# A change to a kernel

A Trainium2 kernel in raw Bass. Each change is traced through the code before it is run; then its result is given, and at the end why.

## The inputs

From the reference program:

~~~python
D_MODEL = 1024
BATCH = 1
SEQ = 256
DEPTH = 2
D_MIX = D_MODEL
GROUP_W = D_MIX // 4
HEAD_DIM = 64
GLA_HEADS = GROUP_W // HEAD_DIM
GLA_GATE_RANK = 16
GLA_GATE_NORMALIZER = 16.0
GLA_CHUNK = 64
FOX_HEADS = GROUP_W // HEAD_DIM
FOX_BLOCK = 128
SSM_HEADS = GROUP_W // HEAD_DIM
SSM_HEAD_DIM = HEAD_DIM
SSM_GROUPS = 2
SSM_STATE = 128
SSM_CONV = 4
SSM_CHUNK = 128
SSM_XBC = GROUP_W + 2 * SSM_GROUPS * SSM_STATE
SC_GROUPS = 4
SC_CONV = 3
D_FF = 2816
EPS = 1e-6
GLA_COLS = 4 * GROUP_W + GLA_GATE_RANK
FOX_COLS = 3 * GROUP_W + FOX_HEADS
SSM_COLS = GROUP_W + SSM_XBC + SSM_HEADS
SC_COLS = 3 * GROUP_W
IN_COLS = GLA_COLS + FOX_COLS + SSM_COLS + SC_COLS
NSA_HEADS = 8
NSA_KV_HEADS = 2
NSA_GROUP = NSA_HEADS // NSA_KV_HEADS
MOBA_HEADS = 8
MIX_WIDTH = (NSA_HEADS + MOBA_HEADS) * HEAD_DIM
ROT_DIM = HEAD_DIM // 4
ROPE_THETA = 500000.0
CMP_LEN = 32
CMP_STRIDE = 16
CMP_HIDDEN = 256
SLC_BLOCK = 64
SLC_TOPN = 16
WINDOW = 512
MOBA_BLOCK = 256
MOBA_TOPK = 3
def setup_inputs(seed=0):
    out = dict(first_inputs(seed))
    for name, value in second_inputs(seed + 1).items():
        if name != "x":
            out[name + "_2"] = value
    return out
def setup_inputs(seed=0):
    import zlib
    import numpy as np
    out = dict(_drawn_inputs(seed))
    spreads = {}
    factors = {'ffn1_norm': 3.231,
     'gla_b_gate': 3.86,
     'gla_norm': 8.0,
     'fox_b_forget': 2.673,
     'fox_q_norm': 6.02,
     'fox_k_norm': 7.46,
     'fox_out_norm': 4.628,
     'ssm_conv_b': 3.214,
     'ssm_norm': 4.972,
     'sc_out_norm': 5.037,
     'ffn2_norm': 5.89,
     'norm_ffn1_2': 8.0,
     'norm_mix_2': 8.0,
     'pos_ck_2': 8.0,
     'pos_cv_2': 18.985,
     'norm_ffn2_2': 8.0,
     'norm_final_2': 7.847}
    for name, (base, spread) in spreads.items():
        noise = np.random.default_rng([zlib.crc32(name.encode()), seed]).standard_normal(out[name].shape)
        drawn = base * np.exp(spread * noise) if base else spread * noise
        out[name] = jnp.asarray(drawn.astype(out[name].dtype))
    for name, factor in factors.items():
        out[name] = (out[name] * factor).astype(out[name].dtype)
    return out
~~~

## The kernel

This version passes the check below. Parts that the changes do not touch are left out, as marked.

~~~python
from contextlib import ExitStack
import numpy as np
import concourse.bass as bass
from concourse import mybir
F32 = mybir.dt.float32
F32R = mybir.dt.float32r
I32 = mybir.dt.int32
ALU = mybir.AluOpType
ACT = mybir.ActivationFunctionType
AX = mybir.AxisListType.X
P = 128
SEQ, D, FF, DEPTH = 256, 1024, 2816, 2
NT = SEQ // P
KD = D // P
# ... lines 15 to 24 left out
WO_SLOTS = KD
# ... lines 26 to 38 left out
XBC1, XBC2, XBC0, ROWS, ZG, GG, FQ, FK, GQ, GK, FV, GV, DC, DV, DB = range(CHUNKS1 // 2)
# ... lines 40 to 51 left out
KSW, Q0, KVC, GATES, VSW, Q1, M0, MV0, M1, M2, M3, CK, MV1, CV = range(14)
FIRST = {KSW: 0, Q0: 2, KVC: 4, GATES: 6, VSW: 7, Q1: 9, M0: 11, MV0: 13, M1: 15, M2: 17, M3: 19, CK: 21, MV1: 25, CV: 27}
# ... lines 54 to 57 left out
IP_BANK = {KSW: 6, Q0: 4, KVC: 5, GATES: 6, VSW: 5, Q1: 6, M0: 5, MV0: 6, M1: 5, M2: 6, M3: 5, CK: 6, MV1: 5, CV: 0}
ROPE_AT = {LAST[m] + 1 + (m == KSW): m for m in ROPED}
NEIGHBOURS = [i + 8 if i < 8 else i - 8 if i < 16 else i for i in range(32)]
TAKEN = {6: (KVC,), 7: (Q0, GATES), 9: (VSW,), 11: (Q1,), 15: (MV0,), 27: (MV1,)}
# ... lines 62 to 89 left out
PAR1, PAR1_W = columns([("convw", 24), ("convb", 6), ("scw", 6), ("skip", 2), ("rbias", 1), ("ralog", 1), ("gbg", 2),
                        ("fqg", 1), ("fkg", 1), ("gup", GW), ("ygain", KD)])
PAR2, PAR2_W = columns([("posk", NCT), ("posv", NCT), ("ck2", 4 * HD), ("cv2", 2 * HD)])
class Turns:
    def __init__(self):
        self.of, self.count, self.fulls = {}, [0] * 8, [0] * 8
    def add(self, name, bank, by_slot=None, times=1):
        self.of[name] = (bank, self.count[bank], self.fulls[bank], by_slot)
        self.count[bank] += times
        self.fulls[bank] += by_slot is None
def norm_turns(t, w):
    for j in range(KD // 2):
        t.add(("norm", w, j), j)
# ... lines 103 to 132 left out
        for name, bank in AFTER1.get(c, ()):
# ... lines 134 to 158 left out
        for at, name, bank in ((GATES_TURNED, "gatesT", 7), (HID0_TURNED, ("hidT", 0), 7), (KC_DONE, "kc", 7), (CMP_SCORED, "cmp_st", 7), (CMP_BACK, "cmp_s", 2),
                               (CMP_TURNED, "cmp_pt", 2), (HID1_TURNED, ("hidT", 1), 1), (VC_DONE, "vc", 0),
                               (CMP_WEIGHED, ("cmp_o", 0), 2), (CMP_WEIGHED, ("cmp_o", 1), 3)):
# ... lines 162 to 168 left out
class Layer:
    def __init__(self, l, blk):
# ... lines 171 to 175 left out
        self.deep = l + blk * DEPTH
        self.each = self.deep + 1
# ... lines 178 to 197 left out
def build(nc, x_d, w_d, gain_d, last_gain_d, par1_d, par2_d, con_d, out_d):
    with ExitStack() as ctx:
# ... lines 200 to 208 left out
        turned = sb("turned", [P, KD, 2, SEQ], F32R)
        thi, tlo = turned[:, :, 0, :], turned[:, :, 1, :]
        gain = sb("gain", [P, 3 * KD])
# ... lines 212 to 227 left out
        bank = [twin[b // 2][:, (b % 2) * 512:(b % 2 + 1) * 512] for b in range(8)]
# ... lines 229 to 267 left out
        s_raw = [sem(f"raw_loaded{i}") for i in range(RING)]
        hi_done = sem("hi_done")
        split_done = sem("split_done")
        slot_used = sem("slot_used")
        bank_full = [sem(f"bank_full{b}") for b in range(8)]
        bank_read = [sem(f"bank_read{b}") for b in range(8)]
        sq_done = sem("sq_done")
        ones_set = sem("ones_set")
        thi_done = sem("thi_done")
        lower_done, summed, rooted_done = sem("lower_done"), sem("summed"), sem("rooted_done")
        sg_done = sem("sg_done")
        hf_done = sem("hf_done")
        hhi_done = sem("hhi_done")
        act_own, dve_own = sem("act_own"), sem("dve_own")
        sm_max = sem("sm_max")
        events = {}
        def ev(name):
            if name not in events:
                events[name] = sem(name)
            return events[name]
        def wait_full(eng, L, name):
            b, _, _, by_slot = L.turns.of[name]
            if by_slot is None:
                eng.wait_ge(bank_full[b], L.fulls(name) + 1)
            else:
                eng.wait_ge(slot_used, L.slot0 + (by_slot + 1 + RING))
        def wait_drained(eng, L, name):
            b, k = L.bank(name)
            eng.wait_ge(bank_read[b], k + 2)
        def claim(pe, L, name):
            b, k = L.bank(name)
            pe.wait_ge(bank_read[b], k + 1)
            return bank[b]
        def updated(eng, L, w, T, half):
            if w == 0:
                b, k = L.bank(("R", 0) if (T, half) == (NT - 1, 1) else ("acc", 0, T, half))
                eng.wait_ge(bank_read[b], k + 1)
            else:
                wait_drained(eng, L, ("acc", 0, T, half) if w == 1 else ("wo", T, half))
        def ffn_slot(L, w):
# ... lines 308 to 315 stand in the diff
        def gain_of(L, w, k):
            return gain[:, w * KD + k:w * KD + k + 1]
        def psum(L, name):
            return bank[L.bank(name)[0]]
        def full(L, name, ins):
            ins.then_inc(bank_full[L.bank(name)[0]], 1)
        def drained(L, name, ins):
            ins.then_inc(bank_read[L.bank(name)[0]], 1)
        class Own:
            def __init__(self, eng, done):
                self.eng, self.done, self.n = eng, done, 0
            def step(self, ins):
                self.n += 1
                ins.then_inc(self.done, 1)
            def wait(self):
                self.eng.wait_ge(self.done, self.n)
            def link(self, ins):
                self.step(ins)
                self.wait()
        def probs_of(p, h):
            at = (p % 3 * 2 + h) * 384
            return m2("P", 2304)[:, at:at + 384]
        def roped_of(m):
            if m == KSW:
                return m2("kr", 512)
            if m in (Q0, Q1):
                c = (m == Q1) * 512
                return m2("qr", 1024)[:, c:c + 512]
            c = [M0, M1, M2, M3].index(m) * 512
            return m2("mr", 2048)[:, c:c + 512]
        y_sum = xs[:].rearrange("p t n -> p (t n)")[:, 0:1024]
        last_gain = mix[:, SPARE:SPARE + D]
        layers = [Layer(l, blk) for blk in range(2) for l in range(DEPTH)]
        behind = dict(zip(range(len(layers)), layers[1:]))
        block = ctx.enter_context(nc.Block())
        @block.sync
        def _(sp):
            def snap(value):
                return value if isinstance(value, int) else sp.snap(value)
            def load(L, n, i=0):
# ... lines 356 to 358 left out
                if last in L.whole:
                    free = snap(L.slot0 + (last + 1 + RING))
                    sp.wait_ge(slot_used, free)
# ... lines 362 to 365 left out
            def layer(l, blk):
                L = Layer(l, blk)
                mixer = MIX2 if blk else MIX1
                begun = L.deep == 0
# ... lines 370 to 380 left out
                sp.wait_ge(slot_used, done)
# ... lines 382 to 388 left out
                if L.deep == 2 * DEPTH - 1:
                    mixed = snap(L.slot0 + FFN_SLOTS + mixer + RING)
                    sp.wait_ge(slot_used, mixed)
                    sp.dma_start(last_gain, last_gain_d).then_inc(s_par, 16)
                row = snap(L.deep + 1)
                b, k = L.bank(("norm", 2, KD // 2 - 1))
                used = snap(k + 2)
                sp.wait_ge(bank_read[b], used)
                sp.dma_start(gain[:], gain_d[bass.ds(row, 1)].rearrange("a p n -> (a p) n")).then_inc(s_gain, 16)
            def last_uses(place):
                return (sum(p % RING == place for p in positions(MIX1)) + sum(p % RING == place for p in positions(MIX2))) * DEPTH
            for blk in range(2):
                for l in range(DEPTH):
                    layer(l, blk)
            for at, T in enumerate(reversed(range(NT))):
                for half in range(2):
                    cols = slice(half * 512, half * 512 + 512)
                    sp.wait_ge(ev(("left_ready", "right_ready")[half]), at + 1)
                    sp.dma_start(out_d[:, T, cols], xs[:, T, cols]).then_inc(s_out, 16)
            sp.wait_ge(s_out, 2 * NT * 16)
            sp.wait_ge(s_gain, 16 * (2 * DEPTH + 1))
            for place in range(RING):
                sp.wait_ge(s_raw[place], 16 * last_uses(place))
        @block.gpsimd
        def _(pool):
            def split_lo(L, n, i=0):
                place, _ = L.raw_use(n)
                pool.wait_ge(hi_done, L.splits(n) - RING + RING * i)
                nc.gpsimd.tensor_tensor(wlo[:, place, :], raw[:, place, :], whi[:, place, :].bitcast(F32), ALU.subtract).then_inc(split_done, 1)
            pool.sem_inc(split_done, RING)
            for L in layers:
                mixer = MIX2 if L.blk else MIX1
                with pool.Fori(0, FFN_SLOTS // RING) as i:
                    for n in range(RING):
                        split_lo(L, n, i)
                for n in range(FFN_SLOTS, FFN_SLOTS + mixer):
                    if n not in L.whole:
                        split_lo(L, n)
                with pool.Fori(0, FFN_SLOTS // RING) as i:
                    for n in range(RING):
                        split_lo(L, FFN_SLOTS + mixer + n, i)
        @block.tensor
        def _(pe):
            def wait_slot(L, n, i=0):
                pe.wait_ge(split_done, L.splits(n) + RING * i)
            def fm_part(L, n, out, ks, w, start, stop, ready=None, wide=False):
# ... lines 435 to 442 stand in the diff
                    else:
                        pe.matmul(out[:, 0:SEQ], hi, both[:, 0, :], start=start and k == 0, stop=False, skip_group_check=True)
                        pe.matmul(out[:, 0:SEQ], hi, both[:, 1, :], start=False, stop=False, skip_group_check=True)
                    mm = pe.matmul(out[:, 0:SEQ], lo, both[:, 0, :], start=False, stop=stop and k == KD - 1, skip_group_check=True)
                return mm
            def fm_tile(L, n, out, i=0, w=0, ready=None, midway=None, wide=False):
                wait_slot(L, n, i)
                fm_part(L, n, out, range(KD // 2), w, True, False, ready, wide)
                if midway is not None:
# ... lines 452 to 458 stand in the diff
                x_turned(L, w, 1)
                wait_slot(L, n + 1)
                fm_part(L, n + 1, second, low, w, wide, False, None, wide)
                fm_part(L, n, first, high, w, False, True, ready, wide).then_inc(slot_used, 1)
                fm_part(L, n + 1, second, high, w, False, True, None, wide).then_inc(slot_used, 1)
            def root_spread(L, w, name):
                out = claim(pe, L, name)
                pe.wait_ge(ev("root_ready"), 3 * L.deep + w + 1)
                for T in range(NT):
                    mm = pe.matmul(out[:, T * P:(T + 1) * P], stat[:, T:T + 1].to_broadcast([P, P]), ident, start=(T == 0), stop=True,
                                   skip_group_check=True)
                full(L, name, mm)
            def tm_half(L, n, out, T):
                if T == 0:
                    wait_slot(L, n)
                    wait_slot(L, n + 1)
                for k in range(KD):
                    r, c = L.pos[n + k // 4] % RING, (k % 4) * GW
                    hi, lo = whi[:, r, c:c + GW], wlo[:, r, c:c + GW]
                    ahi, alo = thi[:, k, T * P:(T + 1) * P], tlo[:, k, T * P:(T + 1) * P]
                    o = out[:, T * GW:(T + 1) * GW]
                    pe.matmul(o, ahi, hi, start=(k == 0), stop=False)
                    pe.matmul(o, alo, hi, start=False, stop=False)
                    mm = pe.matmul(o, ahi, lo, start=False, stop=(k == KD - 1))
                    if T == NT - 1 and k % 4 == 3:
                        mm.then_inc(slot_used, 1)
            def tm_pair(L, n, out):
                for T in range(NT):
                    tm_half(L, n, out, T)
            def acc_part(L, n, ahi, alo, acc, half, T, first, last):
                r = L.pos[n] % RING
                o = (claim(pe, L, acc(T, half)) if first else psum(L, acc(T, half)))[:]
                hi, lo = whi[:, r, half * 512:(half + 1) * 512], wlo[:, r, half * 512:(half + 1) * 512]
                pe.matmul(o, ahi[:, T * P:(T + 1) * P], hi, start=first, stop=False)
                pe.matmul(o, alo[:, T * P:(T + 1) * P], hi, start=False, stop=False)
                mm = pe.matmul(o, ahi[:, T * P:(T + 1) * P], lo, start=False, stop=last)
                if last and (T, half) != (NT - 1, 1):
                    full(L, acc(T, half), mm)
                return mm
            def acc_slot(L, n, ahi, alo, acc, first=False, i=0):
                wait_slot(L, n, i)
                for half in range(2):
                    for T in range(NT):
                        mm = acc_part(L, n, ahi, alo, acc, half, T, first, False)
                mm.then_inc(slot_used, 1)
            def tail(L, slots, acc, next_norm):
                last = slots[-1][0]
                for half in range(2):
                    for n, ahi, alo, inputs_ready in slots:
# ... lines 508 to 512 left out
                        if half == 1:
                            mm.then_inc(slot_used, 1)
                            if n == slots[0][0]:
                                x_turned(*next_norm, 0)
            def last_tail(L, slots, acc):
# ... lines 518 to 523 left out
                for half in range(2):
                    for n, ahi, alo, _ in slots:
                        mm = acc_part(L, n, ahi, alo, acc, half, NT - 1, False, n == last)
                        if half == 1:
                            mm.then_inc(slot_used, 1)
            def x_turned(L, w, half):
                if L.deep + w == 0:
# ... lines 531 to 533 left out
                outs = [claim(pe, L, ("norm", w, j)) for j in (2 * half, 2 * half + 1)]
                for j, out in zip((2 * half, 2 * half + 1), outs):
# ... lines 536 to 539 left out
                    full(L, ("norm", w, j), mm)
            def ffn(L, f, next_norm):
                base = f * (FFN_SLOTS + (MIX2 if L.blk else MIX1))
                steps0 = (2 * L.deep + f) * STEPS
                accs = lambda T, half: ("acc", f, T, half)
                def gate_up(n, s, turn, i=0, midway=None, wide=True):
                    b, k = L.bank(("up", f, s))
                    pe.wait_ge(bank_read[b], k + turn + 1)
                    fm_tile(L, base + n, bank[2 * s], i, 2 * f, midway=midway, wide=wide)
                    fm_tile(L, base + n + 1, bank[2 * s + 1], i, 2 * f, wide=wide)
# ... lines 550 to 552 left out
                def down(n, step, i=0, first=False):
                    h_ready(step, i)
                    c = (step % 2) * SEQ
                    acc_slot(L, base + n, hhi[:, c:c + SEQ], hlo[:, c:c + SEQ], accs, first, i)
                head(L, 2 * f, base, bank[0], bank[1], wide=True)
                gate_up(2, 1, 0, midway=lambda: root_spread(L, 2 * f, ("R", f)))
                down(4, 0, first=True)
                with pe.Fori(0, STEPS // 2 - 2) as i:
                    gate_up(5, 0, i + 1, i)
                    down(7, 1, i)
                    gate_up(8, 1, i + 1, i)
                    down(10, 2, i)
                gate_up(FFN_SLOTS - 7, 0, STEPS // 2 - 1)
                gate_up(FFN_SLOTS - 5, 1, STEPS // 2 - 1, wide=False)
                slots = []
                for n, step, c in ((FFN_SLOTS - 3, STEPS - 3, SEQ), (FFN_SLOTS - 2, STEPS - 2, 0), (FFN_SLOTS - 1, STEPS - 1, 2 * SEQ)):
                    made = lambda step=step: h_ready(step)
                    slots.append((base + n, hhi[:, c:c + SEQ], hlo[:, c:c + SEQ], made))
                if next_norm is None:
                    last_tail(L, slots, accs)
                else:
                    tail(L, slots, accs, next_norm)
            def mask_scores(out, mask):
                ends = bass.AP(out.tensor, out.offset, [out.ap[0], (2 * P, 2), (1, P)])
                pe.matmul(ends, identR[:], mask.unsqueeze(1).to_broadcast([P, 2, P]), start=True, stop=False, skip_group_check=True)
            half_rows = lambda h: slice(HD * h, HD * h + HD)
            def turn_probs(L, p, probs):
                for h in range(2):
                    out = claim(pe, L, ("pt", p, h))
                    wait_drained(pe, L, ("s", p, h))
                    for c in range(3):
                        mm = pe.transpose(out[:, c * P:(c + 1) * P], probs[:, h * 384 + c * P:h * 384 + (c + 1) * P], ident)
                    full(L, ("pt", p, h), mm)
            def weigh(out, value, turned, first=True):
                for h in range(2):
                    pe.matmul(out[half_rows(h), 0:SEQ], value(h, 0), turned(h)[:, 0:SEQ], start=first, stop=False, skip_group_check=True)
                for h in range(2):
                    mm = pe.matmul(out[half_rows(h), P:SEQ], value(h, 1), turned(h)[:, SEQ:SEQ + P], start=False, stop=True, skip_group_check=True)
                return mm
            def spread(out, factor, tiles):
                for t in range(tiles):
                    for T in range(NT):
                        for h in range(2):
                            c = t * SEQ + T * P
                            mm = pe.matmul(out[half_rows(h), c:c + P], factor(t, T, h).to_broadcast([P, HD]), ident,
                                           start=(t == 0 and T == 0), stop=True, skip_group_check=True)
                return mm
            def early_tile(L, c, n, out):
# ... lines 601 to 607 stand in the diff
                gq, gk, av, bv = (m1(n, 512) for n in ("gq", "gk", "av", "bv"))
# ... lines 609 to 615 stand in the diff
                def gate_logits():
                    out = claim(pe, L, "gla_z")
                    pe.wait_ge(s_par, 16 * L.deep + 16)
                    pe.wait_ge(ev("lr_kept"), L.one)
                    for t in range(2):
                        mm = pe.matmul(out[:, t * SEQ:(t + 1) * SEQ], p1("gup")[0:32, t * P:(t + 1) * P], m1("lrT", SEQ)[0:32, :], start=True, stop=True)
                    full(L, "gla_z", mm)
                def inputs_turned():
                    out = claim(pe, L, "xsT")
                    pe.wait_ge(ev(f"xbc_act{XBC0}"), L.one)
                    for T in range(NT):
                        for t in range(2):
                            mm = pe.transpose(out[:, T * GW + t * P:T * GW + (t + 1) * P], xbcs[:, t, T * P:(T + 1) * P], ident)
                    full(L, "xsT", mm)
                def rows_turned():
                    out = claim(pe, L, "rowsT")
                    pe.wait_ge(ev("rows_rsp"), L.one)
                    for T in range(NT):
                        mm = pe.transpose(out[:, T * P:(T + 1) * P], m1("rsp", SEQ)[:, T * P:(T + 1) * P], ident)
                    full(L, "rowsT", mm)
                def sums(out, squares, at, groups):
                    for T in range(NT):
                        for t in range(2):
                            c = at + T * 4 + t * 2
                            mm = pe.matmul(out[:, c:c + 2], squares[:, t * SEQ + T * P:t * SEQ + (T + 1) * P], groups, start=(T == 0 and t == 0 and at == 0),
                                           stop=True, skip_group_check=True)
                    return mm
                def segments(heads):
                    out = {h: claim(pe, L, f"seg{h}") for h in heads}
                    wait_drained(pe, L, "rows_scratch")
                    for h in heads:
                        mask_scores(out[h], maskT[:])
                    DL, DR = m1("DL", SEQ), m1("DR", SEQ)
                    for h in heads:
                        rows = slice(32 * h, 32 * h + 4)
                        pe.matmul(out[h][:, 0:SEQ], DL[rows, 0:P], DR[rows, :], start=False, stop=False, skip_group_check=True)
                    for h in heads:
                        rows = slice(32 * h, 32 * h + 4)
                        full(L, f"seg{h}", pe.matmul(out[h][:, SEQ:SEQ + P], DL[rows, P:SEQ], DR[rows, P:SEQ], start=False, stop=True, skip_group_check=True))
                def state_scores(g):
# ... lines 656 to 698 left out
                def pair_weighted(t):
                    out = claim(pe, L, f"fox_o{t}")
                    wait_drained(pe, L, ("ip", FV))
# ... lines 702 to 731 left out
                def gla_states_wait():
                    claim(pe, L, "gla_kv")
                    wait_drained(pe, L, "gla_kd")
                    wait_drained(pe, L, ("ip", GV))
# ... lines 736 to 766 left out
                for c in range(2, STAGES1):
# ... lines 768 to 776 left out
                    else:
# ... lines 778 to 782 left out
                        elif c == STAGES1 - 2:
# ... lines 784 to 795 left out
                        full(L, "qk_sums", sums(psum(L, "qk_sums"), m1("fsq", 1024)[:, 512:1024], 8, c_("half")))
                    if c == 17:
                        segments((0, 1))
                        state_scores(0)
                    if c == 18:
                        for i, name in enumerate(("fox_rq", "fox_rk")):
                            out = claim(pe, L, name)
                            wait_drained(pe, L, "qk_sums")
                            full(L, name, spread(out, lambda t, T, e: m1("rf", 16)[:, i * 8 + T * 4 + t * 2 + e:i * 8 + T * 4 + t * 2 + e + 1], 2))
                    if c == 19:
                        segments((2, 3))
                        state_scores(1)
                    if c == 21:
                        state_outputs()
                    if c in (22, 23):
                        pair_weighted(c - 22)
                    if c == 23:
                        branch_sums("ssd")
                    if c == 24:
                        keys_turned()
                        gla_scores()
                        branch_spread("ssd")
                    if c == 25:
                        branch_sums("fox")
                    if c == 26:
                        branch_spread("fox")
                    if c == 27:
                        gla_states()
                    if c == 29:
                        gla_outputs()
                    if c == 30:
                        branch_sums("gla")
                    if c == 31:
                        branch_spread("gla")
                        branch_sums("sc")
                    if c == 32:
                        branch_spread("sc")
            def second_mixer(L):
                kr, qr, mr = m2("kr", 512), m2("qr", 1024), m2("mr", 2048)
                vsw, mv = m2("vsw", 512), m2("mv", 1024)
# ... lines 836 to 842 stand in the diff
                    else:
                        early_tile(L, c, n, out[:, (c - FIRST[m]) * SEQ:(c - FIRST[m] + 1) * SEQ])
                def compress(c, s, n, out):
                    if s == 0:
                        pe.wait_ge(ev(f"blk{int(c)}"), L.one)
                    place, uses = L.raw_use(n)
                    pe.wait_ge(s_raw[place], 16 * uses + 16)
                    for k in range(4):
                        step = 4 * s + k
                        at, wide = (c * NCT + step) * 2 * NCMP, 32 if step < NCT - 1 else 2 * NCMP
                        mm = pe.matmul(out[32 * k:32 * k + wide, 0:256], m2("blk", 960)[:, at:at + wide], raw[:, place, k * 256:(k + 1) * 256],
                                       start=(s == 0), stop=(s == CMP_SLOTS - 1), skip_group_check=True)
                    mm.then_inc(slot_used, 1)
                def pair_scores(p):
                    kind, r = pair_of(p)
                    if kind == "moba":
                        q, k = mr[:, r * 512:r * 512 + SEQ], mr[:, r * 512 + SEQ:(r + 1) * 512]
                    else:
                        q, k = qr[:, r * SEQ:(r + 1) * SEQ], kr[:, (kind == "win") * SEQ:((kind == "win") + 1) * SEQ]
                    last = 3 + r if kind == "moba" else 1 + r // 2
                    out = [claim(pe, L, ("s", p, h)) for h in range(2)]
                    wait_drained(pe, L, ("rot", ROPED[last]))
                    for h in range(2):
                        rows = slice(HD * h, HD * h + HD)
                        pe.matmul(out[h][:, 0:P], q[rows, 0:P], k[rows, 0:P], start=True, stop=False, skip_group_check=True)
                    for h in range(2):
                        rows = slice(HD * h, HD * h + HD)
                        full(L, ("s", p, h), pe.matmul(out[h][:, P:3 * P], q[rows, P:2 * P], k[rows, :], start=False, stop=True, skip_group_check=True))
                def value(p, h, T):
                    kind, r = pair_of(p)
                    if kind == "moba":
                        c = r // 2 * 512 + T * GW + r % 2 * P + h * HD
                        return mv[:, c:c + HD]
                    c = T * GW + (kind == "win") * P + h * HD
                    return vsw[:, c:c + HD]
                def weighted(p):
                    out = claim(pe, L, sums_of(p)) if sums_begin(p) else psum(L, sums_of(p))
                    wait_drained(pe, L, ("ip", VSW if p < 8 else MV0 if p < 10 else MV1))
                    for h in range(2):
                        wait_drained(pe, L, ("pt", p, h))
# ... lines 883 to 947 left out
                for c in range(2, MIX2):
# ... lines 949 to 958 left out
                    else:
                        n = c - CHUNKS
                        k = (n + 4) % KD
# ... lines 962 to 964 left out
                        elif n < KD - 2:
# ... lines 966 to 968 left out
                        elif n == KD - 2:
# ... lines 970 to 975 left out
                    if c == KC_DONE:
                        pe.wait_ge(s_par, 16 * L.deep + 16)
# ... lines 978 to 988 left out
            pe.sem_inc(slot_used, RING)
# ... lines 990 to 997 left out
        def _(act):
            def split_hi(L, n, i=0):
                place, uses = L.raw_use(n)
                act.wait_ge(s_raw[place], 16 * uses + 16 * i + 16)
                act.wait_ge(slot_used, L.slot0 + (L.before(n) + 1 + RING) + RING * i)
# ... lines 1003 to 1010 left out
            def upper_x(L, w, half):
                for j in (2 * half, 2 * half + 1):
                    wait_full(act, L, ("norm", w, j))
                    for c in range(2):
                        k = 2 * j + c
                        nc.scalar.activation(turned_x(w, k)[:, 0, :], psum(L, ("norm", w, j))[:, c * SEQ:(c + 1) * SEQ], ACT.Copy,
# ... lines 1017 to 1020 left out
            def norm(L, w, soon):
                if w == 0:
                    act.wait_ge(s_gain, 16 * L.deep + 16)
# ... lines 1024 to 1034 left out
                if L.deep + w == 0:
                    nc.scalar.dma_start(con[:, P:CON_W], con_d[:, P:CON_W]).then_inc(s_rest, 16)
            def normalised(L):
                root_kept(L, ("R", "mix"))
                for j in range(KD // 2):
                    act.wait_ge(ev("rescaled"), 4 * L.deep + j + 1)
                    nc.scalar.copy(thi[:, 2 * j:2 * j + 2, :], psum(L, ("norm", 1, j))[:].rearrange("p (k n) -> p k n", k=2)).then_inc(ev("upper_again"), 1)
                    if j < 3:
                        split_hi(L, FFN_SLOTS + AHEAD + 1 + j)
            def ffn(L, f, last=False):
                base = f * (FFN_SLOTS + (MIX2 if L.blk else MIX1))
                steps0 = (2 * L.deep + f) * STEPS
                def lower_kept(s, j, up, i=0):
                    act.wait_ge(slot_used, L.slot0 + (base + up + 1 + RING) + RING * i)
                    nc.scalar.copy(kept[:, s], tiles[s][:, :, SEQ:2 * SEQ]).then_inc(lower_done, 1)
                def step(s, j, between, behind, i=0, at=None):
                    c = s * SEQ if at is None else at
# ... lines 1052 to 1073 left out
            def first_mixer(L, own):
# ... lines 1075 to 1101 left out
                act.wait_ge(s_par, 16 * L.deep + 16)
                normalised(L)
                for c in range(STAGES1):
# ... lines 1105 to 1115 left out
                    if c == 22:
                        take(("ip", FV), m1("bv", 512), psum(L, ("ip", FV))[:])
# ... lines 1118 to 1121 left out
                    if c == 24:
                        wait_full(act, L, ("ip", GV))
                        nc.scalar.copy(m1("avs", 256)[0:HD, :], psum(L, ("ip", GV))[HD:2 * HD, 0:GW])
                        drained(L, ("ip", GV), nc.scalar.copy(m1("av", 512), psum(L, ("ip", GV))[:]))
# ... lines 1126 to 1169 left out
            def second_mixer(L, own):
# ... lines 1171 to 1173 left out
                keep = {VSW: m2("vsw", 512), MV0: m2("mv", 1024)[:, 0:512], MV1: m2("mv", 1024)[:, 512:1024]}
                def taken(m):
# ... lines 1176 to 1183 left out
                    elif m in (Q0, Q1):
# ... lines 1185 to 1187 left out
                    elif m == GATES:
# ... lines 1189 to 1223 left out
                for c in range(MIX2):
# ... lines 1225 to 1251 left out
                    if c - 1 == CMP_WEIGHED:
                        for j in range(2):
                            act.wait_ge(ev("y_summed"), L.l * 2 + (j + 1))
                            if j == 0:
                                act.wait_ge(slot_used, L.slot0 + (FFN_SLOTS + LAST[MV1] + 1 + RING))
# ... lines 1257 to 1262 left out
            for at, L in enumerate(layers):
                mixer = MIX2 if L.blk else MIX1
                norm(L, 0, (1, 2, 3) if at == 0 else (AHEAD - 1,))
                ffn(L, 0)
                norm(L, 1, (FFN_SLOTS + AHEAD - 1,))
                (first_mixer, second_mixer)[L.blk](L, own)
                nc.scalar.preload_act_table_set("silu_and_others")
                norm(L, 2, ())
# ... lines 1271 to 1281 left out
        def _(dve):
            def inverse_root(own, out, sums, n, count, after=None):
                v, vh, t = (sums[:, c:c + n] for c in (32, 64, 96))
                own.step(dve.tensor_scalar(v, sums[:, 0:n], 1.0 / count, EPS, ALU.mult, ALU.add))
                own.step(dve.tensor_scalar(vh, sums[:, 0:n], -0.5 / count, -0.5 * EPS, ALU.mult, ALU.add))
                own.wait()
                own.link(dve.tensor_scalar(t.bitcast(I32), v.bitcast(I32), 1, None, ALU.logical_shift_right))
                own.link(dve.tensor_scalar(out.bitcast(I32), t.bitcast(I32), -1.0, float(0x5f3759df), ALU.mult, ALU.add))
                for step in range(3):
                    own.link(dve.tensor_tensor(t, vh, out, ALU.mult))
                    own.link(dve.tensor_tensor(t, t, out, ALU.mult))
                    if step < 2 or after is None:
                        ins = dve.scalar_tensor_tensor(out, t, 1.5, out, ALU.add, ALU.mult)
                    else:
                        own.link(dve.scalar_tensor_tensor(v, t, 1.5, out, ALU.add, ALU.mult))
                        ins = dve.tensor_tensor(out, v, after, ALU.mult)
                    if step < 2:
                        own.link(ins)
                return ins
            def roots(own, squares_done, ready):
                dve.wait_ge(sq_done, squares_done)
                zero, v, t, vh = (bank[7][:, 2 * i:2 * i + NT] for i in range(4))
                y = stat[:, 0:NT]
                own.link(dve.memset(zero, 0.0))
                for T in range(NT):
                    own.step(dve.scalar_tensor_tensor(v[:, T:T + 1], zero[:, 0:1], stat[:, P + T:P + T + 1], stat[:, P + NT + T:P + NT + T + 1],
                                                      ALU.add, ALU.add))
                own.wait()
                own.link(dve.tensor_scalar(v, v, EPS, None, ALU.add))
                own.step(dve.tensor_scalar(vh, v, -0.5, None, ALU.mult))
                own.link(dve.tensor_scalar(t.bitcast(I32), v.bitcast(I32), 1, None, ALU.logical_shift_right))
                own.link(dve.tensor_scalar(y.bitcast(I32), t.bitcast(I32), -1.0, float(0x5f3759df), ALU.mult, ALU.add))
                for step in range(3):
                    own.link(dve.tensor_tensor(t, vh, y, ALU.mult))
                    own.link(dve.tensor_tensor(t, t, y, ALU.mult))
                    if step < 2:
                        own.link(dve.scalar_tensor_tensor(y, t, 1.5, y, ALU.add, ALU.mult))
                dve.scalar_tensor_tensor(y, t, 1.5, y, ALU.add, ALU.mult).then_inc(ready, 1)
            def lower_x(L, w, half):
                for j in (2 * half, 2 * half + 1):
                    dve.wait_ge(thi_done, 28 * L.deep + ((0, 8, 20)[w] + 2 * j + 2))
                    for c in range(2):
                        k = 2 * j + c
# ... lines 1325 to 1330 stand in the diff
                        drained(L, ("norm", w, j), ins)
            def add_to_x(L, name, factor, half, tiles=range(NT)):
                for T in tiles:
                    wait_full(dve, L, name(T, half))
                    part = x[:, T, half * 512:(half + 1) * 512]
                    drained(L, name(T, half), dve.scalar_tensor_tensor(part, psum(L, name(T, half))[:], factor, part, ALU.mult, ALU.add))
            def norm(L, own, w, added=None):
                for half in range(2):
                    if added is not None:
                        add_to_x(*added, half)
                    lower_x(L, w, half)
                roots(own, L.deep * (6 * NT) + (w + 1) * 2 * NT, ev("root_ready"))
            def normalised(L):
                wait_drained(dve, L, ("R", "mix"))
                def scaled(j):
                    out = psum(L, ("norm", 1, j))
                    for c in range(2):
                        part = out[:, c * SEQ:(c + 1) * SEQ]
                        ins = dve.scalar_tensor_tensor(part, part, gain_of(L, 1, 2 * j + c), root[:], ALU.mult, ALU.mult)
                    ins.then_inc(ev("rescaled"), 1)
                def lower(j):
                    dve.wait_ge(ev("upper_again"), 4 * L.deep + j + 1)
                    drained(L, ("norm", 1, j), dve.tensor_tensor(tlo[:, 2 * j:2 * j + 2, :], psum(L, ("norm", 1, j))[:].rearrange("p (k n) -> p k n", k=2),
                                                                 thi[:, 2 * j:2 * j + 2, :].bitcast(F32), ALU.subtract))
                scaled(0)
                for j in range(1, KD // 2):
                    scaled(j)
                    lower(j - 1)
                lower(KD // 2 - 1)
            def rooted(own, L, m):
                out = psum(L, ("ip", m))[:].rearrange("p (t n) -> p t n", t=2)
                own.link(dve.tensor_tensor(out, out, root[:].unsqueeze(1).to_broadcast([P, 2, SEQ]), ALU.mult))
            def ffn(L, f):
                base = f * (FFN_SLOTS + (MIX2 if L.blk else MIX1))
                steps0 = (2 * L.deep + f) * STEPS
                def step(s, j, up, i=0, at=None, wide=True):
                    c = s * SEQ if at is None else at
                    both, gate, h = tiles[s][:, :, 0:SEQ], kept[:, s, 0, :], tiles[s][:, 1, 0:SEQ]
                    if wide:
                        dve.wait_ge(lower_done, (2 * L.deep + f) * (STEPS - 1) + (j + 1) + 2 * i)
                        dve.tensor_tensor(both, both, kept[:, s], ALU.add).then_inc(summed, 1)
                        dve.wait_ge(summed, (2 * L.deep + f) * (STEPS - 1) + (j + 1) + 2 * i)
                    else:
                        dve.wait_ge(slot_used, L.slot0 + (base + up + 1 + RING) + RING * i)
# ... lines 1375 to 1395 left out
            def convolve(own, dst, src, weights, taps):
                for k in reversed(range(taps)):
                    back = taps - 1 - k
                    for t, d in enumerate(dst):
# ... lines 1400 to 1406 left out
                        elif t < len(dst) - 1:
# ... lines 1408 to 1411 left out
            def first_mixer(L, own):
# ... lines 1413 to 1416 left out
                dve.wait_ge(s_par, 16 * L.deep + 16)
# ... lines 1418 to 1537 left out
                def lower(b, hi, lo):
                    own.wait()
                    dve.wait_ge(thi_done, 28 * L.deep + (16 + BRANCHES.index(b) + 1))
# ... lines 1541 to 1652 left out
            def second_mixer(L, own):
                two = lambda ap: ap.rearrange("p (t n) -> p t n", t=2)
                dve.wait_ge(s_par, 16 * L.deep + 16)
# ... lines 1656 to 1688 left out
                def rope_products(m):
# ... lines 1690 to 1696 left out
                    elif m in (Q0, Q1):
# ... lines 1698 to 1751 left out
                def moba_remainders(p):
                    dve.wait_ge(thi_done, 28 * L.deep + (16 + p - 7))
# ... lines 1754 to 1827 left out
            norm(layers[0], own, 0)
            for at, L in enumerate(layers):
                ffn(L, 0)
                norm(L, own, 1, (L, lambda T, half: ("acc", 0, T, half), 0.5))
                (first_mixer, second_mixer)[L.blk](L, own)
                norm(L, own, 2, (L, lambda T, half: ("wo", T, half), 1.0))
                ffn(L, 1)
                if at in behind:
                    norm(behind[at], own, 0, (L, lambda T, half: ("acc", 1, T, half), 0.5))
# ... lines 1837 to 1913 left out
def first_mixer_slots(w_in, w_out):
# ... lines 1915 to 1923 left out
    parts = {XBC1: xbc[1], XBC2: xbc[2], XBC0: xbc[0],
             ROWS: [fm_slot(scattered([(16, part["a_lr"])] + rows))],
             ZG: fm(part["c_z"]), GG: fm(part["a_g"]), FQ: fm(part["b_q"]), FK: fm(part["b_k"]), GQ: fm(part["a_q"]), GK: fm(part["a_k"]),
             FV: tm_slots(part["b_v"]), GV: tm_slots(part["a_v"]), DC: fm(part["d_c"]), DV: fm(part["d_v"]), DB: fm(part["d_b"])}
    out = [slot for m in range(CHUNKS1 // 2) for slot in parts[m]]
    return out + [w_out[k * P:(k + 1) * P] for b in BRANCHES for k in (GAIN_AT[b], GAIN_AT[b] + 1)]
def second_mixer_slots(w_in, w_ck1, w_cv1, w_out):
# ... lines 1931 to 1938 left out
    parts = {KSW: [fm(k_slc), fm(k_win)], Q0: heads[0:2], GATES: [fm_slot(scattered([(0, by_branch)]))],
             VSW: tm_slots(np.concatenate([v_slc, v_win], axis=1)), KVC: [fm(k_cmp), fm(v_cmp)], Q1: heads[2:4],
             M0: turned[0], MV0: tm_slots(moba[:, 1024:1280]), CK: squeeze[0], M1: turned[1], M2: turned[2], M3: turned[3],
             MV1: tm_slots(moba[:, 1280:1536]), CV: squeeze[1]}
# ... lines 1943 to 1959 left out
def first_parameters(a, l):
# ... lines 1961 to 1978 left out
    put("ygain", np.concatenate([a[n][l] for n in ("gla_norm", "fox_out_norm", "ssm_norm", "sc_out_norm")]).reshape(KD, P).T)
# ... lines 1980 to 1988 left out
def kernel(**inputs):
# ... lines 1990 to 1994 left out
    arrays = {
        "x": np.ascontiguousarray(a["x"][0].reshape(NT, P, D).transpose(1, 0, 2)),
        "w": stream(a),
        "gain": np.concatenate([np.stack(gains).reshape(2 * DEPTH, 3 * KD, P).transpose(0, 2, 1),
                                np.zeros((1, P, 3 * KD), np.float32)]),
# ... lines 2000 to 2010 left out
~~~

## The check

Each version is built for the chip and then run in the instruction-level simulator with its race detector on. The run must end, and the outputs must be finite and agree with the reference within bounds. A version can fail by a data race, a semaphore race, a deadlock, NaN or inf, wrong values, a read of memory that it has not written, or a refusal by the build. The simulator fills memory that was never written with NaN and refuses most reads of bytes that still belong to an earlier tile.

## Change 1, to the kernel above

~~~diff
--- before.py
+++ after.py
@@ -308,8 +308,11 @@
             return AHEAD + (0, FFN_SLOTS, FFN_SLOTS + (MIX2 if L.blk else MIX1))[w]
         def turned_x(w, k):
             return turned[:, k] if w == 0 else early[k // 4][:, k % 4]
-        def early_ready(eng, L, w, j):
-            if w == 1:
+        def early_ready(eng, L, w, k):
+            j = k // 2
+            if k % 2 == 0:
+                eng.wait_ge(ev("first_lower"), 12 * L.deep + 4 * w + j + 1)
+            elif w == 1:
                 eng.wait_ge(ev("early_lower"), 4 * L.deep + j + 1)
             else:
                 wait_drained(eng, L, ("norm", w, j))
@@ -435,8 +438,8 @@
                 r = L.pos[n] % RING
                 for k in ks:
                     both = turned_x(w, k)
-                    if ready is not None and k % 2 == 0:
-                        ready(k // 2)
+                    if ready is not None:
+                        ready(k)
                     hi, lo = whi[:, r, k * P:(k + 1) * P], wlo[:, r, k * P:(k + 1) * P]
                     if wide:
                         pe.matmul(out, hi, both.rearrange("p c n -> p (c n)"), start=start and k == 0, stop=False, skip_group_check=True)
@@ -452,7 +455,7 @@
                     midway()
                 fm_part(L, n, out, range(KD // 2, KD), w, False, True, ready, wide).then_inc(slot_used, 1)
             def head(L, w, n, first, second, wide=False):
-                ready = lambda j: early_ready(pe, L, w, j)
+                ready = lambda k: early_ready(pe, L, w, k)
                 low, high = range(KD // 2), range(KD // 2, KD)
                 wait_slot(L, n)
                 fm_part(L, n, first, low, w, True, False, ready, wide)
@@ -601,7 +604,16 @@
                 if c in (2, 3):
                     fm_tile(L, n, out, w=1, midway=(lambda: root_spread(L, 1, ("R", "mix"))) if c == 2 else None)
                 else:
-                    fm_tile(L, n, out, ready=(lambda j: wait_drained(pe, L, ("norm", 1, j))) if c == 4 else None)
+                    fm_tile(L, n, out)
+            def normal_tiles(L, n, out):
+                ready = lambda k: wait_drained(pe, L, ("norm", 1, k // 2)) if k % 2 == 0 else None
+                first, second = out[:, 0:SEQ], out[:, SEQ:2 * SEQ]
+                wait_slot(L, n)
+                fm_part(L, n, first, range(6), 0, True, False, ready)
+                wait_slot(L, n + 1)
+                fm_part(L, n + 1, second, range(6), 0, False, False)
+                fm_part(L, n, first, range(6, KD), 0, False, True, ready).then_inc(slot_used, 1)
+                fm_part(L, n + 1, second, range(6, KD), 0, False, True).then_inc(slot_used, 1)
             def first_mixer(L):
                 xbcs = m1("xbcs", 6 * SEQ).rearrange("p (t n) -> p t n", t=6)
                 fT = m1("fT", 1024).rearrange("p (c t n) -> p c t n", c=2, t=2)
@@ -609,7 +621,11 @@
                 def chunk(c):
                     m, n = c // 2, FFN_SLOTS + slot1(c)
                     out = claim(pe, L, ("ip", m)) if c % 2 == 0 else psum(L, ("ip", m))
-                    if m in (FV, GV):
+                    if c == 4:
+                        normal_tiles(L, n, out)
+                    elif c == 5:
+                        return
+                    elif m in (FV, GV):
                         tm_half(L, FFN_SLOTS + slot1(2 * m), out, c % 2)
                     else:
                         early_tile(L, c, n, out[:, c % 2 * SEQ:(c % 2 + 1) * SEQ])
@@ -836,7 +852,11 @@
                 def chunk(c):
                     m, n = OF_CHUNK[c], FFN_SLOTS + c
                     out = claim(pe, L, ("ip", m)) if c == FIRST[m] else psum(L, ("ip", m))
-                    if m in (VSW, MV0, MV1):
+                    if c == 4:
+                        normal_tiles(L, n, out)
+                    elif c == 5:
+                        return
+                    elif m in (VSW, MV0, MV1):
                         tm_half(L, FFN_SLOTS + FIRST[m], out, c - FIRST[m])
                     elif m in (CK, CV):
                         compress(m == CV, c - FIRST[m], n, out)
@@ -1325,6 +1345,8 @@
                         xhi, xlo = (turned_x(w, k)[:, i, :] for i in range(2))
                         ins = dve.scalar_tensor_tensor(xlo, psum(L, ("norm", w, j))[:, c * SEQ:(c + 1) * SEQ], gain_of(L, w, k),
                                                        xhi.bitcast(F32), ALU.mult, ALU.subtract)
+                        if c == 0:
+                            ins.then_inc(ev("first_lower"), 1)
                     if w == 1:
                         ins.then_inc(ev("early_lower"), 1)
                     else:
~~~

### Trace

1. The hunks, in order.
- `early_ready` takes `k` instead of `j`. An even `k` waits on the new semaphore `first_lower` at `12 * L.deep + 4 * w + j + 1`. An odd `k` keeps the old wait (`early_lower` for w=1, `bank_read` of the norm turn for w=0 and 2).
- `fm_part` calls `ready(k)` for every `k`, not `ready(k // 2)` for even `k`.
- `head` passes `k` through its lambda.
- `early_tile` drops the `ready` of c == 4. The new `normal_tiles` runs slots n and n+1 interleaved into columns 0:256 and 256:512 of one bank.
- In both mixers, `chunk(4)` calls `normal_tiles` and `chunk(5)` returns.
- `lower_x` on the Vector engine adds an increment of `first_lower` on the c == 0 instruction.

2. The count of `first_lower`. `lower_x` handles j = 0, 1 for half 0 and j = 2, 3 for half 1, one increment per j. Each norm therefore gives 4, and the Vector stream runs w = 0, 1, 2 per layer: `norm(layers[0], own, 0)`, then w=1, w=2, then `norm(behind[at], own, 0, ...)`. At layer 0, w=0, j=0 the threshold is 1. At layer 1, w=1, j=2 it is 12+4+2+1 = 19; the increments before that are 12 from layer 0, 4 from w=0, and the third of w=1, which makes 19. At deep 3, w=2, j=3 it is 36+8+4 = 48, the total of 4 layers. A single engine increments it, so the counts agree.

3. What the even wait covers. The c == 0 instruction writes xlo of k = 2j. It comes after `dve.wait_ge(thi_done, ... 2 * j + 2)`, so xhi of k = 2j (and of k = 2j+1) is complete. The PE's reads of `both` at even k are therefore ordered. For odd k the old wait follows the c == 1 instruction. The operand reads of `head` are covered.

4. Did the old wait protect anything besides the operands? For w = 0 and 2 it was `wait_drained(eng, L, ("norm", w, j))`, which waits until the Vector engine has finished reading the norm turn's PSUM bank. `norm_turns` has `t.add(("norm", w, j), j)`, so norm turn j lives in bank j. In `ffn`, the call is `head(L, 2 * f, base, bank[0], bank[1], wide=True)`: the outputs are bank 0 and bank 1, with no `claim` in `head`. The only thing that frees bank 0 for this write was `ready(0)`.

5. Run `head` for layer 0, f = 0, w = 0. `wait_slot(L, n)` waits on `split_done`, which `split_lo` on GPSIMD raises for the weights and which carries no ordering from the Vector engine's work on bank 0. `fm_part` then reaches k = 0. `ready(0)` is now only `first_lower >= 1`. The next instruction is the wide matmul `pe.matmul(out, hi, both..., start=True)`, writing bank 0, columns 0:512, on all 128 partitions.

6. At that moment on the Vector engine, j = 0: c = 0 read `psum(L, ("norm", 0, 0))[:, 0:256]` and raised `first_lower` to 1. The next instruction is c = 1, which reads `psum(...)[:, 256:512]` of the same bank 0 and only on completion does `drained(L, ("norm", w, j), ins)`. The PE passes its wait when c = 0 completes, while c = 1 is yet to start or under way. Nothing between the two orders the matmul's write of columns 256:512 after that read. The odd-k wait for `bank_read` is reached only after the three matmuls of k = 0 have been issued.

7. Is there an earlier wait in the PE stream that covers it? `x_turned(L, w, 0)` comes before `head` and claims the banks for the norm transposes themselves; it precedes the Vector reads, so it cannot wait for them. `x_turned(L, w, 1)` comes after the low half. The lines before the first `head` in the tensor block are left out, yet a PE wait for the bank-0 drain there would make the old `ready(0)` redundant, and no printed line has one. The overlap remains open.

8. Consequence. The Trainium skill's PSUM page states that a TensorE write and a VectorE access to one bank and quadrant at once raise a collision, even at disjoint columns. Here the columns also overlap: c = 1 could multiply matmul sums by the gain and spoil xlo of k = 1. The same happens for w = 2 (f = 1) in every layer.

9. j = 1 in the same head: k = 2 waits for its `first_lower`, while bank 1 holds norm turn 1. `second` in bank 1 starts only after k = 3 waited for the drain of j = 1, so bank 1 is safe. For j = 2 and 3 the PE writes banks 0 and 1 only, while the Vector engine reads banks 2 and 3. The conflict is limited to bank 0 at k = 0.

10. w = 1: the old wait was `early_lower`, which never freed the bank. The norm banks are kept for `normalised` until its own drain, so the head's output has to be elsewhere. The caller is left out; no fault is shown.

11. `normal_tiles`: `first` starts with start=True at k = 0, clearing the bits of the whole bank. `second` starts at start=False with its columns 256:512 clear, so it overwrites and then accumulates. The two groups use disjoint columns and only one of them clears. k = 0 to 5 wait for the drains of norm 0, 1, 2, and k = 6 for norm 3. `second` needs no waits of its own, because its high part follows the wait for j = 3.

12. Could the interleave deadlock? Slot 4's `slot_used` still comes before slot 5's, and before the change slot 4's use also needed the drain of j = 3. The new demand is that slot 5 is split before slot 4 is released; that would block if slot 5's ring place waited for slot 4, a ring of one place. The six-k split leaves `chunk(5)` without work, and both `slot_used` increments remain, so the counts hold. `KVC` has FIRST 4 with chunks 4 and 5, and `XBC0` is m = 2, so both pairs share one bank.

13. Weighing: the counts and the accumulation of `normal_tiles` hold. The bank-0 write in `head` is unordered against the Vector engine's c = 1 read on every schedule, from the first layer's first norm, ahead of any mixer code. The forecast is a data race on PSUM bank 0, with wrong values only as a later effect.

Verdict before the run: it fails with a data race (chance of passing: 4 in 100).

### Result

The version failed with a data race.

~~~text
PsumBankConflict: PSUM bank conflict (core 0): PE WRITE(twin0) and the earlier DVE READ(twin0) both use PSUM bank 0, partitions 0-31, and nothing orders them: the earlier instruction is DVE instruction #3 and engine PE is only synchronized with DVE instructions through #2.
Prior Instruction I-11285 : DVE TensorScalarPtr out=[dt.float32r@turned_set+768:[[4096, 128], [1, 256]]] in=[dt.float32@twin0_set+256:[[1024, 128], [1, 256]], dt.float32@gain_set+1:[[24, 128], [1, 1]], dt.float32@turned_set+512:[[4096, 128], [1, 256]]] op0=AluOpType.mult reverse0=False op1=AluOpType.subtract reverse1=False apply_transpose=False is_tensor_scalar_addr=False is_scalar_tensor_tensor=True is_tensor_tensor_scan=False negate_second_output=False  update:S[bank_read0]++1
Current Instruction I-1465 :  PE Matmult wait:S[first_lower]>=1 out=[dt.float32@twin0_set:[[1024, 128], [1, 512]]] in=[dt.float32r@turned_set:[[4096, 128], [1, 512]], dt.float32r@whi_set:[[6144, 128], [1, 128]]] start_tensor_calc=True stop_tensor_calc=False tile_size=(128, 128) tile_position=(0, 0) 
~~~

## Trying a fix

Step 6 found this fault: DVE instruction #3 is the c == 1 read of `twin0_set+256`, raising `bank_read0`, while the PE `Matmult` over columns 0:512 waits only for `first_lower` >= 1. One repair is to restore the bank 0 drain before k = 0 when w is 0 or 2.

~~~diff
--- before.py
+++ after.py
@@ -311,5 +311,5 @@
         def early_ready(eng, L, w, k):
             j = k // 2
-            if k % 2 == 0:
+            if k % 2 == 0 and (w == 1 or k > 0):
                 eng.wait_ge(ev("first_lower"), 12 * L.deep + 4 * w + j + 1)
             elif w == 1:
~~~

For w = 0 and 2, k = 0 now waits for `bank_read` of norm turn 0, after the c == 1 read. Bank 1 is first written after k = 3 waits for its drain, and k = 2, 4, 6 keep the finer wait. No increment or threshold changes. The remaining risk is a fault further on, in `normal_tiles` or in the w = 1 head, whose caller is left out; the printed counts and ring order speak against one. Chance of passing: 89 in 100.

The patched version passed the check.

The run confirms that the drain before k = 0 orders the bank 0 pair and that nothing hidden behind it fails the check; the patched version was not run on a chip. The patch cures the fault. It gives up the early start of k = 0 for w = 0 and 2, where the wait at k = 1 now repeats it. No run tested the finer waits alone. The forecast's "ring order" rests on the left-out line of `RING`.

## Why change 1 failed

The message states the rule that decides the case: two engines' accesses to one PSUM bank and partitions need an order between them. Before the change, `wait_drained(eng, L, ("norm", w, j))` did two jobs for w = 0 and 2: it covered the operands, and it freed the bank that `head` overwrites without a `claim`.

A chip could be harmed as well: the Trainium skill's PSUM page says that accesses which overlap in this way raise `PSUM_COLLISION` and that the colliding reader mostly gets wrong data. Whether the two overlap in time on a chip was not tested.

The trace in hindsight. The forecast was right. Steps 4 to 6 decided it. Step 7 left open whether an unseen PE wait covers the bank; the message settles that none does at the first head. Step 13's "on every schedule" is borne out for the first head by the message, which finds that nothing orders the pair. Step 8's spoiled xlo was not observed, because the run stopped at the race. Step 10 rested on a left-out caller, and the ring remark in step 12 on the value of `RING`, whose line is left out; the `whi` row of 6144 elements in the message, at 1024 per slot, points to six places. The `first_lower` counts of step 2 recompute: 19 and 48. Step 6 miscounts in one place: `ffn` calls `head` with `wide=True`, so `fm_part` issues two matmuls for k = 0, not three; the order it describes holds. The patched version keeps `normal_tiles` and the `first_lower` increments unchanged and passes, which supports steps 2, 11 and 12.

To carry over. When a wait is replaced by an earlier signal, list everything the old wait ordered: here it released the PSUM bank that the same matmul overwrites, besides making the operands ready.
